# A change to a kernel

A Trainium2 kernel in raw Bass. Each change is traced through the code before it is run; then its result is given, and at the end why.

## The inputs

From the reference program:

~~~python
D_MODEL = 2048
BATCH = 1
SEQ = 512
DEPTH = 1
CHUNK = 64
WINDOW = 128
WIN_CHUNKS = WINDOW // CHUNK
HEAD_DIM = 64
ATTN_WIDTH = D_MODEL // 2
N_Q_HEADS = ATTN_WIDTH // HEAD_DIM
N_KV_HEADS = 2
Q_PER_KV = N_Q_HEADS // N_KV_HEADS
KV_WIDTH = N_KV_HEADS * HEAD_DIM
POOL_WIDTH = D_MODEL - ATTN_WIDTH
POOL_WINDOWS = (2, 4, 8, 16)
N_POOL_GROUPS = len(POOL_WINDOWS)
POOL_GROUP = POOL_WIDTH // N_POOL_GROUPS
MIX_WIDTH = ATTN_WIDTH + POOL_WIDTH
MIX_IN = ATTN_WIDTH + 2 * KV_WIDTH + POOL_WIDTH
N_MEM = 256
X_HEADS = 4
X_HEAD_DIM = 128
X_WIDTH = X_HEADS * X_HEAD_DIM
N_GROUPS = 4
EXPERTS_PER_GROUP = 8
N_EXPERTS = N_GROUPS * EXPERTS_PER_GROUP
TOP_K = 2
D_FF_EXPERT = D_MODEL // 4
MOE_BLOCK = 128
EPS = 1e-6
NEG_INF = -1e30
kernel_name = "hybrid_swa_pool_memxattn_hmoe"
_drawn_inputs = setup_inputs
def setup_inputs(seed: int = 0) -> dict:
    key = jax.random.key(seed)
    ks = jax.random.split(key, 25)
    f32 = jnp.float32
    nrm = lambda k, shape, scale: jax.random.normal(k, shape, f32) * scale
    gain = lambda k, shape: 1.0 + 0.02 * jax.random.normal(k, shape, f32)
    L = DEPTH
    return {
        "x": nrm(ks[0], (BATCH, SEQ, D_MODEL), 1.0),
        "mem": nrm(ks[1], (BATCH, N_MEM, D_MODEL), 1.0),
        "mix_norm_g": gain(ks[2], (L, D_MODEL)),
        "w_in": nrm(ks[3], (L, D_MODEL, MIX_IN), D_MODEL ** -0.5),
        "q_norm_g": gain(ks[4], (L, HEAD_DIM)),
        "k_norm_g": gain(ks[5], (L, HEAD_DIM)),
        "sink_logits": nrm(ks[6], (L, N_Q_HEADS), 0.5),
        "pool_w": nrm(ks[7], (L, N_POOL_GROUPS, POOL_GROUP, POOL_GROUP), POOL_GROUP ** -0.5),
        "pool_scale": gain(ks[8], (L, POOL_WIDTH)),
        "w_out": nrm(ks[9], (L, MIX_WIDTH, D_MODEL), MIX_WIDTH ** -0.5),
        "xattn_norm_g": gain(ks[10], (L, D_MODEL)),
        "mem_norm_g": gain(ks[11], (L, D_MODEL)),
        "xq_w": nrm(ks[12], (L, D_MODEL, X_WIDTH), D_MODEL ** -0.5),
        "xkv_w": nrm(ks[13], (L, D_MODEL, 2 * X_WIDTH), D_MODEL ** -0.5),
        "xq_norm_g": gain(ks[14], (L, X_HEAD_DIM)),
        "xk_norm_g": gain(ks[15], (L, X_HEAD_DIM)),
        "xo_w": nrm(ks[16], (L, X_WIDTH, D_MODEL), X_WIDTH ** -0.5),
        "ffn_norm_g": gain(ks[17], (L, D_MODEL)),
        "router_group_w": nrm(ks[18], (L, D_MODEL, N_GROUPS), D_MODEL ** -0.5),
        "router_group_b": nrm(ks[19], (L, N_GROUPS), 0.01),
        "router_expert_w": nrm(ks[20], (L, N_GROUPS, D_MODEL, EXPERTS_PER_GROUP), D_MODEL ** -0.5),
        "router_expert_b": nrm(ks[21], (L, N_GROUPS, EXPERTS_PER_GROUP), 0.01),
        "expert_w_gate": nrm(ks[22], (L, N_EXPERTS, D_MODEL, D_FF_EXPERT), D_MODEL ** -0.5),
        "expert_w_up": nrm(ks[23], (L, N_EXPERTS, D_MODEL, D_FF_EXPERT), D_MODEL ** -0.5),
        "expert_w_down": nrm(ks[24], (L, N_EXPERTS, D_FF_EXPERT, D_MODEL), D_FF_EXPERT ** -0.5),
    }
def setup_inputs(seed=0):
    import zlib
    import numpy as np
    out = dict(_drawn_inputs(seed))
    spreads = {}
    factors = {'mix_norm_g': 2.712,
     'q_norm_g': 6.319,
     'k_norm_g': 8.0,
     'sink_logits': 3.421,
     'xattn_norm_g': 8.0,
     'mem_norm_g': 5.878,
     'xq_norm_g': 5.533,
     'xk_norm_g': 8.0,
     'router_group_b': 32.384,
     'router_expert_b': 47.192,
     'ffn_norm_g': 8.0}
    for name, (base, spread) in spreads.items():
        noise = np.random.default_rng([zlib.crc32(name.encode()), seed]).standard_normal(out[name].shape)
        drawn = base * np.exp(spread * noise) if base else spread * noise
        out[name] = jnp.asarray(drawn.astype(out[name].dtype))
    for name, factor in factors.items():
        out[name] = (out[name] * factor).astype(out[name].dtype)
    return out
~~~

## The kernel

This version passes the check below. Parts that the changes do not touch are left out, as marked.

~~~python
from contextlib import ExitStack
import concourse.bass as bass
from concourse import mybir
P = 128
F32 = mybir.dt.float32
I32 = mybir.dt.int32
F32R = mybir.dt.float32r
ALU = mybir.AluOpType
ACT = mybir.ActivationFunctionType
AX = mybir.AxisListType.X
ds = bass.ds
D = 2048
S = 512
NT = S // P
KD = D // P
HD = 64
# ... lines 17 to 24 left out
XD = 128
POOLT = 8
NG, EPG = 4, 8
NE = NG * EPG
FF = 512
KF = FF // P
EPS = 1e-6
NEG = -1e30
SLOTS = 64
MORE = -(-S // SLOTS) - 1
NOVER = 2 * ((2 * S // (SLOTS + 1) + 1) // 2)
NBLK = NE + NOVER
TCOL = NBLK + 2
ABSENT = 1024
ROUND = 1.5 * 2.0 ** 29
CHK = 2048
# ... lines 41 to 47 stand in the diff
NCOL = NG + NE
def hybrid_block(nc, x, mem, mix_norm_g, w_in, q_norm_g, k_norm_g, sink_logits, pool_w, pool_scale,
                 w_out, xattn_norm_g, mem_norm_g, xq_w, xkv_w, xq_norm_g, xk_norm_g, xo_w, ffn_norm_g,
                 router_group_w, router_group_b, router_expert_w, router_expert_b,
                 expert_w_gate, expert_w_up, expert_w_down, out):
    hn_dram = nc.dram_tensor("normed_rows", (S, D), F32, kind="Internal").ap()
    with ExitStack() as ctx:
        def sb(name, shape, dt=F32):
            return ctx.enter_context(nc.sbuf_tensor(name, shape, dt))
        def sem(name):
            return ctx.enter_context(nc.semaphore(name))
        with ExitStack() as shared:
            shared.enter_context(nc.sbuf_tensor("slots_0_1", [P, 2 * CHK], F32))
            in_hi = shared.enter_context(nc.sbuf_tensor("w_in_high", [P, 2, KD // 2, P], F32R))
            in_lo = shared.enter_context(nc.sbuf_tensor("w_in_low", [P, 2, KD // 2, P], F32R))
            att_lo = shared.enter_context(nc.sbuf_tensor("attention_low", [P, KD // 2, S], F32R))
# ... lines 64 to 66 left out
        with nc.sbuf_tensor("normed_low", [P, NT, KD, P], F32R) as h_lo:
            pass
        X = sb("residual", [P, NT, D])
        with nc.sbuf_tensor("mix_high", [P, KD, S], F32R) as mix_hi:
            pass
        with ExitStack() as shared:
            shared.enter_context(nc.sbuf_tensor("below_last_y_low", [P, 6144], F32))
            last_lo = shared.enter_context(nc.sbuf_tensor("last_y_low", [P, 4, 512], F32R))
        H = sb("transposed_acts", [P, KD, S])
        with ExitStack() as shared:
            shared.enter_context(nc.sbuf_tensor("below_y", [P, D], F32))
            last_hi = shared.enter_context(nc.sbuf_tensor("last_y_high", [P, 4, 512], F32R))
            y_hi = shared.enter_context(nc.sbuf_tensor("y_high", [P, 4, 512], F32R))
            spread = shared.enter_context(nc.sbuf_tensor("spread", [P, S], F32R))
            shared.enter_context(nc.sbuf_tensor("ramp_of_tokens", [P, S], F32))
            last_spread = shared.enter_context(nc.sbuf_tensor("last_spread", [P, S], F32R))
        with nc.sbuf_tensor("pool_low", [P, KD // 2, S], F32R) as pool_lo:
            pass
        PB = sb("proj_buffer", [P, NCT * S])
        with ExitStack() as shared:
# ... lines 87 to 90 left out
            shared.enter_context(nc.sbuf_tensor("below_block_tokens", [P, 96], F32))
            Bv_r = shared.enter_context(nc.sbuf_tensor("block_tokens", [P, 2 * NT, TCOL], F32R))
        with nc.sbuf_tensor("y_low", [P, 4, 512], F32R) as y_lo:
# ... lines 94 to 109 left out
        cols = sb("slot_columns", [P, 1], I32)
# ... lines 111 to 113 left out
        ps = ctx.enter_context(nc.psum_tensor("ps", [P, 8, 512], F32))
        def slot(s):
            return ring[:, s * CHK:(s + 1) * CHK]
        hs = PB[:, 0:2 * D].rearrange("p (b d) -> p b d", b=2)
# ... lines 118 to 120 left out
        wr = PB[:, 8192:8192 + KD * NCOL].rearrange("p (k c) -> p k c", c=NCOL)
        tri = PB[:, 8768:8896]
        tokf = PB[:, 8960:8960 + TCOL]
        gate = PB[:, 9024:9024 + TCOL]
# ... lines 125 to 130 left out
        vB = PB[:, 4096:5120].rearrange("p (e t c) -> p e t c", e=2, t=NT)
        spare = PB[:, 4096:6144].rearrange("p (t n) -> p t n", n=512)
        Hf = H[:, :, :].rearrange("p k s -> p (k s)")
        PTX = slot(7)[:, 0:1024]
        qn = slot(7)[:, 1024:1536].rearrange("p (h n) -> p h n", n=XD)
        junk = slot(7)[:, 1536:2048]
# ... lines 137 to 142 stand in the diff
        memx = scr[:, 0:4096].rearrange("p (t d) -> p t d", t=2)
        memT = scr[:, 4096:8192].rearrange("p (k m) -> p k m", m=NM)
        sqm = scr[:, 8192:9216]
        rtm = scr[:, 9216:10240]
        bias = scr[:, 0:3072].rearrange("p (h n) -> p h n", n=WIN)
        Ssb = scr[:, 3072:4608].rearrange("p (h n) -> p h n", n=WIN)
# ... lines 149 to 161 left out
        G_MIX, G_XAT, G_MEM, G_FFN = 0, KD, 2 * KD, 3 * KD
        G_POOL = 4 * KD
        G_Q, G_K, G_XQ, G_XK = (G_POOL + POOLT + j for j in range(4))
        landed = [sem(f"landed{s}") for s in range(NSLOT)]
        used = sem("chunks_used")
# ... lines 167 to 268 left out
        xsT_ready = sem("xsT_ready")
        gu_copied = sem("gu_copied")
        gu_turned = sem("gu_turned")
        sil_ready = sem("sil_ready")
        act_ready = sem("act_ready")
        y_act = sem("y_act")
# ... lines 275 to 280 stand in the diff
        stored = sem("stored")
        act_link = sem("act_link")
        dve_link = sem("dve_link")
        pool_link = sem("pool_link")
        xkv_v = xkv_w[0].rearrange("(k p) n -> p k n", p=P)
        w_in_v = w_in[0].rearrange("(k p) n -> p k n", p=P)
# ... lines 287 to 291 left out
        OUT_ORDER = (2, 3, 0, 1)
        for half in range(2):
            for c in range(4):
                early.append((9 + len(early) % 3, xkv_v[:, 4 * c:4 * c + 4, half * XW:(half + 1) * XW], XW))
# ... lines 296 to 299 left out
        for n, ct in enumerate([8] + list(range(8)) + list(range(9, NCT))):
# ... lines 301 to 311 left out
        SEQ_XO = len(early)
        for c in range(4):
            early.append((8 + c, xo_v[:, c:c + 1, :], D))
        UE = SEQ_XO - 1
# ... lines 316 to 318 left out
        early_loads = [sum(1 for e in early if e[0] == s) for s in range(NSLOT)]
# ... lines 320 to 324 left out
        def chunk_landed(eng, n):
            eng.wait_ge(landed[early[n][0]], 16 * (loads_before[n] + 1))
# ... lines 327 to 341 left out
        carve([("m1", (NT, NG + 1)), ("m2", (NT, NG + 1)), ("cand", (NT * (NG + 1), EPG)), ("ti", (NT, NG + 1)),
# ... lines 343 to 346 left out
               ("inside", (NT, NE)), ("beyond", (NT, NE)), ("place", (NT, NE)), ("sel", (2, NT, NE)), ("at", (2, NT)),
# ... lines 348 to 352 left out
        block = ctx.enter_context(nc.Block())
        gate_v = expert_w_gate[0].rearrange("e (p c k) n -> e p c (k n)", c=2, k=8)
        up_v = expert_w_up[0].rearrange("e (p c k) n -> e p c (k n)", c=2, k=8)
        down_v = expert_w_down[0].rearrange("e (p c f) n -> e p c (f n)", c=2, f=2)
        def expert_unit(e, u):
# ... lines 358 to 363 stand in the diff
            return (4, 0, 2, 6, 8, 10)[u]
        def unit(u):
            return ring[:, unit_slot(u) * CHK:(unit_slot(u) + 2) * CHK]
        @block.sync
        def _(sp):
            for t in range(2):
                sp.dma_start(memx[:, t, :], mem[0, t * P:(t + 1) * P, :]).then_inc(mem_in[t], 16)
            for n, (s, src, width) in enumerate(early):
                if n in (2, 3):
                    for t in range(2 * n - 4, 2 * n - 2):
                        sp.dma_start(X[:, t, :], x[0, t * P:(t + 1) * P, :]).then_inc(x_in[t], 16)
                if n == SEQ_OUT + 1:
                    sp.wait_ge(halves_used, HALVES_IN)
                if n == SEQ_OUT + 3:
                    for t in range(NT):
                        sp.dma_start(X[:, t, :], x[0, t * P:(t + 1) * P, :]).then_inc(x_again, 16)
                if n == SEQ_XO:
                    sp.wait_ge(halves_used, HALVES_IN + 32)
                last = [m for m in range(n) if early[m][0] == s]
                if last:
                    sp.wait_ge(used, last[-1] + 1)
                sp.dma_start(slot(s).rearrange("p (k n) -> p k n", n=width), src).then_inc(landed[s], 16)
            for u in range(6):
                if u == 1:
                    sp.wait_ge(used, SEQ_XQ + 2)
                if u == 2:
                    sp.wait_ge(xq_done, NT)
                if u == 3:
                    sp.wait_ge(o_done, 28)
                    sp.wait_ge(parts_done, 32)
                sp.dma_start(unit(u), expert_unit(0, u)).then_inc(landed[unit_slot(u)], 16)
            def load_extra(j):
                at = j % 2 * CHK
                for buf in extra[j]:
                    n = buf.shape[1]
                    sp.dma_start(buf, expert_unit(EXTRA, j // 2)[:, at:at + n]).then_inc(extra_in, 16)
                    at += n
            sp.wait_ge(hn_stored[1], 32)
            sp.wait_ge(h_turned, 56)
            load_extra(0)
            sp.wait_ge(logits_done, 1)
            load_extra(1)
            load_extra(2)
            sp.wait_ge(table_ready, 1)
            load_extra(3)
            def load_units(e, b, which):
                for u in which:
                    sp.wait_ge(used, b * 6 + (UE - 6 + u + 1))
                    sp.dma_start(unit(u), expert_unit(e, u)).then_inc(landed[unit_slot(u)], 16)
            def load_expert(e, b):
                load_units(e, b, range(6))
            for half in range(2):
                for u in range(2):
                    if half == 0:
                        sp.wait_ge(first_used, u + 1)
                    else:
                        sp.wait_ge(used, UE + u + 1)
                    sp.dma_start(unit(u)[:, half * CHK:(half + 1) * CHK], expert_unit(1, u)[:, half * CHK:(half + 1) * CHK]
                                 ).then_inc(landed[unit_slot(u)], 16)
            load_units(1, 1, range(2, 6))
            for b in range(2, EXTRA):
                load_units(b, b, range(6))
# ... lines 426 to 438 stand in the diff
                sp.dma_start(out[0, t * P:(t + 1) * P, side * 1024:(side + 1) * 1024],
                             X[:, t, side * 1024:(side + 1) * 1024]).then_inc(stored, 16)
            sp.wait_ge(stored, 16 * 2 * NT)
        @block.gpsimd
        def _(pool):
# ... lines 444 to 455 left out
            link(g.tensor_scalar(io64[:, :], io[:, :], float(SLOTS), None, ALU.mult))
# ... lines 457 to 463 left out
            for i in range(4 * NT):
                t, b = i // 4, i % 4
                pool.wait_ge(h_hi_ready, i + 1)
                g.tensor_tensor(h_lo[:, t, 4 * b:4 * b + 4, :], whole[:, i % 2, :].rearrange("p (k n) -> p k n", n=P),
                                mix_hi[:, 4 * b:4 * b + 4, t * P:(t + 1) * P].bitcast(F32),
                                ALU.subtract).then_inc(h_lo_ready, 1)
            pool.wait_ge(kx_ready, 2)
            pool.wait_ge(used, 8)
# ... lines 472 to 497 left out
            for h in range(NH):
# ... lines 499 to 502 left out
                g.tensor_scalar(part, part, -slope, None, ALU.mult).then_inc(bias_reset, 1)
            pool.wait_ge(ramp_ready, 1)
            for i in range(8):
# ... lines 506 to 518 left out
                g.tensor_tensor(u, wsum[:, c, 16:528], u, ALU.subtract).then_inc(d_ready, 1)
                pool.wait_ge(d_ready, i + 1)
            pool.wait_ge(used, SEQ_POOL + 1)
# ... lines 522 to 524 left out
            for grp in range(NG):
                pool.dma_start(wr[:, :, grp * EPG:(grp + 1) * EPG],
                               router_expert_w[0, grp].rearrange("(p k) e -> p k e", k=KD)).then_inc(router_in, 16)
            pool.dma_start(wr[:, :, NE:NCOL], router_group_w[0].rearrange("(p k) e -> p k e", k=KD)).then_inc(router_in, 16)
# ... lines 529 to 539 left out
            def gather(pair):
# ... lines 541 to 545 left out
                else:
                    wait_past(pool, xs_turned, turned_)
                    g.tensor_copy(cols[:, 0:1], tokf[:, ds(column, 1)]).then_inc(idx_copied, 1)
# ... lines 549 to 561 left out
            more = pool.value_load(meta[0:1, NOVER:NOVER + 1], min_val=0, max_val=NOVER)
# ... lines 563 to 567 left out
        def _(act):
# ... lines 569 to 589 left out
            def root_of(T):
                act.wait_ge(ssq_done, T + 1)
                a.activation(stat[:, 1, T:T + 1], stat[:, 0, T:T + 1], ACT.Sqrt, bias=eps[:, 0:1],
                             scale=1.0 / D).then_inc(root_done, 1)
# ... lines 594 to 625 left out
            for b in range(2):
                act.wait_ge(xk_ss, b + 1)
                a.activation(rtm[:, b * 512:(b + 1) * 512], ps[:, b, :], ACT.Sqrt, bias=eps[:, 0:1],
                             scale=1.0 / XD).then_inc(xk_root, 1)
# ... lines 630 to 645 left out
            def root(n):
# ... lines 647 to 649 left out
                a.activation(rt[:, n % 2, :], ps[:, (n - 1) % 4, :], ACT.Sqrt, bias=eps[:, 0:1],
                             scale=1.0 / HD).then_inc(q_root, 1)
# ... lines 652 to 701 left out
            def pool_high(m):
                if m < 7:
                    act.wait_ge(pool_done, m + 1)
                else:
                    act.wait_ge(used, SEQ_POOL + 1)
                a.activation(mix_hi[:, 8 + m, :], ps[:, POOL_BANKS[m % 3], :], ACT.Copy,
                             scale=gT[:, G_POOL + m:G_POOL + m + 1]).then_inc(pool_hi_ready, 1)
            def attention_high(i):
# ... lines 710 to 712 left out
                a.activation(mix_hi[:, part[0], part[1]], a_raw[:, part[0], part[1]], ACT.Copy).then_inc(att_hi_ready, 1)
            def weights_high(u):
# ... lines 715 to 719 left out
                a.activation(w_hi[:, (u + 2) % 4], chunk(n, 512)[:, 2 * (u % 2):2 * (u % 2) + 2, :],
                             ACT.Copy).then_inc(w_hi_ready, 1)
# ... lines 722 to 748 left out
            def query_squares(t):
# ... lines 750 to 756 left out
                a.activation(qstat[:, 1, t, :], qstat[:, 0, t, :], ACT.Sqrt, bias=eps[:, 0:1],
                             scale=1.0 / XD).then_inc(xq_root, 1)
# ... lines 759 to 766 left out
            def probs_out(t):
                act.wait_ge(xp_turned, 2 * t + 1)
                a.activation(PTX[:, 0:512], ps[:, 6, :], ACT.Copy).then_inc(xpt_act, 1)
# ... lines 770 to 775 left out
            def scaled_rows(t):
# ... lines 777 to 782 left out
                for m in range(4):
                    k = 4 * ((m + 2) % 4)
                    a.activation(hs[:, t % 2, :].rearrange("q (k p) -> q k p", p=P)[:, k:k + 4, :],
                                 X[:, t, :].rearrange("q (p k) -> q k p", k=KD)[:, k:k + 4, :], ACT.Copy,
                                 scale=stat[:, 2, 10 + t:11 + t]).then_inc(rows_ready, 1)
# ... lines 788 to 810 left out
            a.activation(tri_r[:, :], tri, ACT.Copy).then_inc(rounded_ready, 1)
            a.activation(ones_r[:, :], ones[:, :], ACT.Copy).then_inc(rounded_ready, 1)
            a.activation(M_r[:, NT, :], io[:, 0:NE], ACT.Copy, scale=0.0).then_inc(rounded_ready, 1)
            cross_squares(3)
            root_of(13)
            scaled_rows(3)
            a.activation(sm[:, 4, 0:1], eps[:, 0:1], ACT.Exp)
            act.wait_ge(gmax_done, 1)
# ... lines 819 to 837 stand in the diff
            with act.Fori(1, NE // 2 - 1) as it:
                b = it * 2
                block_act(b, 0)
                block_act(b + 1, 1)
            more = act.value_load(meta[0:1, NOVER:NOVER + 1], min_val=0, max_val=NOVER)
            with act.If(more > 0):
                with act.Fori(NE // 2 - 1, NBLK // 2) as it:
                    b = it * 2
# ... lines 846 to 853 stand in the diff
            links = [0]
            def link(ins):
                links[0] += 1
                ins.then_inc(dve_link, 1)
                dve.wait_ge(dve_link, links[0])
            def wide(ap, *shape):
                return ap.broadcast_to(list(shape))
            def scale_front(T, rows):
# ... lines 862 to 864 left out
                v.tensor_scalar(rows, rows, stat[:, 2, T:T + 1], None, ALU.mult).then_inc(front_scaled, 1)
# ... lines 866 to 868 left out
            def turned(T, dstT, at, gcol):
                for b in range(4):
                    dve.wait_ge(h_turned, T * 4 + b + 1)
                    v.tensor_tensor(dstT[:, 4 * b:4 * b + 4, at:at + P],
                                    ps[:, b, :].rearrange("p (k n) -> p k n", n=P),
                                    wide(gT[:, gcol + 4 * b:gcol + 4 * b + 4].unsqueeze(2), P, 4, P),
                                    ALU.mult).then_inc(hT_ready, 1)
# ... lines 876 to 880 left out
            for t in range(2):
                for b in range(4):
                    dve.wait_ge(h_turned, t * 4 + b + 1)
                    v.tensor_tensor(memT[:, 4 * b:4 * b + 4, t * P:(t + 1) * P],
                                    ps[:, 4 * t + b, :].rearrange("p (k n) -> p k n", n=P),
                                    wide(gT[:, G_MEM + 4 * b:G_MEM + 4 * b + 4].unsqueeze(2), P, 4, P),
                                    ALU.mult).then_inc(hT_ready, 1)
            def rows_turned(t):
                for b in range(4):
# ... lines 890 to 893 left out
                    v.tensor_tensor(whole[:, i % 2, :].rearrange("p (k n) -> p k n", n=P),
                                    ps[:, b, :].rearrange("p (k n) -> p k n", n=P),
                                    wide(gT[:, G_MIX + 4 * b:G_MIX + 4 * b + 4].unsqueeze(2), P, 4, P),
                                    ALU.mult).then_inc(hT_ready, 1)
# ... lines 898 to 904 left out
            for b in range(2):
                dve.wait_ge(xk_root, b + 1)
                link(v.reciprocal(rtm[:, b * 512:(b + 1) * 512], rtm[:, b * 512:(b + 1) * 512]))
                v.scalar_tensor_tensor(out=kx[:, 2 * b:2 * b + 2, :].rearrange("p h n -> p (h n)"),
                                       in0=ps[:, 4 + b, :], scalar=gT[:, G_XK:G_XK + 1],
                                       in1=rtm[:, b * 512:(b + 1) * 512],
                                       op0=ALU.mult, op1=ALU.mult).then_inc(kx_ready, 1)
            rows_turned(3)
            def cut_tile(v_, s, half):
# ... lines 914 to 917 left out
                v.tensor_tensor(in_lo[:, half], raw, in_hi[:, half].bitcast(F32), ALU.subtract).then_inc(w_lo_ready, 1)
# ... lines 919 to 929 left out
            def normed_keys():
# ... lines 931 to 933 left out
                for g in range(2):
                    half = slice(g * HD, (g + 1) * HD)
# ... lines 936 to 945 left out
            def normed_queries(n):
                dve.wait_ge(q_root, n + 1)
                link(v.reciprocal(rt[:, n % 2, :], rt[:, n % 2, :]))
                v.scalar_tensor_tensor(out=proj[:, n - 1, :], in0=ps[:, 4 + (n - 1) % 4, :], scalar=gT[:, G_Q:G_Q + 1],
                                       in1=rt[:, n % 2, :], op0=ALU.mult, op1=ALU.mult).then_inc(q_ready, 1)
# ... lines 951 to 963 left out
            def softmax_top(i):
# ... lines 965 to 970 left out
                for n, j in enumerate(SCORE_BANKS):
                    dve.wait_ge(scores_done, 4 * i + n + 1)
                    v.scalar_tensor_tensor(out=Ssb[:, 2 * j:2 * j + 2, :],
                                           in0=ps[:, j, 0:2 * WIN].rearrange("p (h n) -> p h n", n=WIN),
                                           scalar=HD ** -0.5, in1=bias[:, 8 * g + 2 * j:8 * g + 2 * j + 2, :],
                                           op0=ALU.mult, op1=ALU.add).then_inc(scores_read, 1)
# ... lines 977 to 1198 left out
            v.tensor_tensor(M_r[:, 0:NT, :].rearrange("p t (g e) -> p t g e", e=EPG), of_groups("both"), gh_e,
                            ALU.mult).then_inc(picks, 1)
# ... lines 1201 to 1203 left out
            v.tensor_tensor(r["gs"], L[:, :, NE:NCOL], wide(r["m1"][:, :, NG].unsqueeze(2), P, NT, NG),
                            ALU.subtract).then_inc(gmax_done, 1)
# ... lines 1206 to 1219 left out
            link(v.tensor_tensor(r["place"], r["beyond"], r["inside"], ALU.add))
# ... lines 1221 to 1230 left out
            v.tensor_tensor(Bv_r[:, :, :].rearrange("p (k t) c -> p k t c", k=2), r["one"].rearrange("p (k t) c -> p k t c", k=2),
                            wide(tok[:, :].unsqueeze(1).unsqueeze(3), P, 2, NT, TCOL), ALU.mult).then_inc(block_onehot, 1)
# ... lines 1233 to 1238 left out
            v.tensor_scalar(cols[0:SLOTS, :], ps[0:SLOTS, 4, 0:1], float(ABSENT), None, ALU.add).then_inc(first_ids, 1)
            v.tensor_scalar(cols[SLOTS:P, :], ps[0:SLOTS, 4, 1:2], float(ABSENT), None, ALU.add).then_inc(first_ids, 1)
# ... lines 1241 to 1243 left out
            link(v.tensor_tensor(r["w"][:, 0], r["gg"], r["w"][:, 1], ALU.mult))
            link(v.tensor_tensor(r["w"][:, 1], r["w"][:, 0], r["et"], ALU.mult))
            v.tensor_tensor(r["Bw"], r["one"], wide(r["w"].rearrange("p k t -> p (k t)").unsqueeze(2), P, 2 * NT, TCOL),
                            ALU.mult).then_inc(gates_onehot, 1)
# ... lines 1248 to 1251 left out
            link(v.tensor_scalar(r["ev"][:, NOVER:NOVER + 1], r["upto"][:, NE - 1:NE], 1.0 / SLOTS, None, ALU.mult))
            link(v.tensor_copy(meta, r["ev"][0:1, :]))
            dve.wait_ge(gates_done, 1)
            link(v.tensor_copy(gate[0:SLOTS, :], ps[0:SLOTS, 5, 0:TCOL]))
            v.tensor_copy(gate[SLOTS:P, :], ps[0:SLOTS, 5, 0:TCOL]).then_inc(table_ready, 1)
            def turn_evac(pair):
                for q in range(4):
                    dve.wait_ge(xs_turned, pair * 4 + (q + 1))
                    v.tensor_tensor(xsT[:, 4 * q:4 * q + 4, :],
                                    ps[:, TURN_BANKS[q], :].rearrange("p (k n) -> p k n", n=P),
                                    wide(gF[:, 4 * q:4 * q + 4].unsqueeze(2), P, 4, P),
                                    ALU.mult).then_inc(xsT_ready, 1)
            def add_part_of(i, bank, done, signal):
                t, side = part_of(i)
                dve.wait_ge(part_done, done)
                part = X[:, t, side * 1024:(side + 1) * 1024]
                v.tensor_tensor(part, ps[:, bank:bank + 2, :].rearrange("p b n -> p (b n)"), part,
                                ALU.add).then_inc(signal, 1)
# ... lines 1270 to 1278 stand in the diff
                dve.wait_ge(y_act, b * 2 + (side + 1))
                v.scalar_tensor_tensor(out=low[par * SLOTS:(par + 1) * SLOTS, 2 * side:2 * side + 2, :], in0=ps[rows, 4:6, :],
                                       scalar=gate[rows, ds(b, 1)],
                                       in1=high[par * SLOTS:(par + 1) * SLOTS, 2 * side:2 * side + 2, :].bitcast(F32),
                                       op0=ALU.mult, op1=ALU.subtract).then_inc(y_dve, 1)
            def block_dve(b, par, pair):
                if par == 0 and pair is not None:
                    add_parts(pair * 8 - 8, 0)
                gated(b)
                if par == 0 and pair is not None:
                    add_parts(pair * 8 - 8, 1)
                if par == 1:
                    turn_evac(1 if pair is None else pair + 1)
                    v.tensor_scalar(spread[:, :], tramp, tokf[:, ds(b - 1, 1)], None, ALU.is_equal).then_inc(spread_ready, 1)
                for side in range(2):
                    y_rest(b, par, side, y_hi, y_lo)
# ... lines 1295 to 1308 stand in the diff
            block_dve(0, 0, None)
            block_dve(1, 1, None)
            with dve.Fori(1, NE // 2 - 1) as it:
                b = it * 2
                block_dve(b, 0, it)
                block_dve(b + 1, 1, it)
            more = dve.value_load(meta[0:1, NOVER:NOVER + 1], min_val=0, max_val=NOVER)
            with dve.If(more > 0):
                with dve.Fori(NE // 2 - 1, NBLK // 2) as it:
# ... lines 1318 to 1320 left out
                for half in range(2):
                    add_parts(4 * NBLK - 8, half, last=True)
            with dve.If(more < 1):
                last_blocks()
        @block.tensor
        def _(pe):
            mm, turn = nc.tensor.matmul, nc.tensor.transpose
# ... lines 1328 to 1330 left out
            def turn_tile(T, rows, first):
# ... lines 1332 to 1338 left out
            def memory_keys(c):
                chunk_landed(pe, c)
                w = chunk(c, XW)
                for kk in range(4):
                    k = 4 * c + kk
                    for f in range(XH):
                        ins = mm(ps[:, 4 + f // 2, (f % 2) * NM:(f % 2 + 1) * NM], w[:, kk, f * P:(f + 1) * P],
                                 memT[:, k, :], start=(k == 0 and f % 2 == 0), stop=(k == KD - 1),
                                 skip_group_check=True)
                ins.then_inc(used, 1)
            def memory_values(c):
# ... lines 1350 to 1356 left out
                ins.then_inc(used, 1)
# ... lines 1358 to 1371 left out
            for b in range(2):
                mm(ps[:, b, :], ones[:, :], sqm[:, b * 512:(b + 1) * 512], start=True, stop=True).then_inc(xk_ss, 1)
# ... lines 1374 to 1380 left out
            def col_tile(n, bank, between=None):
                for half in range(2):
                    pe.wait_ge(w_hi_ready, n * 2 + (half + 1))
                    pe.wait_ge(w_lo_ready, n * 2 + (half + 1))
                    for kk in range(KD // 2):
                        k = half * (KD // 2) + kk
                        high_k = mix_hi[:, k, :].rearrange("p (t n) -> p t n", n=P)
                        for part, (w_, h_) in enumerate(((in_hi, high_k), (in_hi, h_lo[:, :, k, :]), (in_lo, high_k))):
                            ins = mm(ps[:, bank, :].rearrange("p (t n) -> p t n", n=P), w_[:, half, kk, :], h_, start=(k == 0 and part == 0),
                                     stop=(k == KD - 1 and part == 2))
                            if half == 1 and kk == 0 and part == 0:
                                ins.then_inc(used, 1)
# ... lines 1393 to 1395 left out
            def head_sums(n, bank, b):
                pe.wait_ge(q_sq, n + 1)
                mm(ps[:, bank, :], blk[:, :], sq[:, b, :], start=True, stop=True).then_inc(q_ss, 1)
# ... lines 1399 to 1413 left out
            def scores(i):
                t, g = i // 2, i % 2
                for m in (0, 4, 1, 5, 2, 6, 3, 7):
                    hp = slice(m // 4 * HD, (m // 4 + 1) * HD)
                    for at, n, col in WINDOW[m % 2]:
                        ins = mm(ps[:, m // 2, (m % 2) * WIN + at:(m % 2) * WIN + at + n],
                                 proj[hp, 4 * g + m % 4, t * P:(t + 1) * P],
                                 kdup[hp, g, t * P + col:t * P + col + n], start=True, stop=True,
                                 skip_group_check=True)
# ... lines 1423 to 1486 left out
            def out_products(n, t, u):
                c, half = OUT_ORDER[u // 2 % 4], u % 2
# ... lines 1489 to 1578 left out
            def xvalues(t):
# ... lines 1580 to 1585 left out
                for h in range(XH):
                    for m in range(2):
                        ins = mm(ps[:, 3, h * P:(h + 1) * P], vx[:, m, h * P:(h + 1) * P],
                                 PTX[:, (2 * h + m) * P:(2 * h + m + 1) * P], start=(m == 0), stop=(m == 1),
                                 skip_group_check=True)
# ... lines 1591 to 1669 left out
            mm(ps[:, 5, 0:(NT + 1) * NE], tri_r[:, :], M_r[:, :, :].rearrange("p t e -> p (t e)"), start=True, stop=False,
               skip_group_check=True)
            for t in range(NT):
                later = NT - t
                ins = mm(ps[:, 5, (t + 1) * NE:(NT + 1) * NE].rearrange("p (t e) -> p t e", e=NE), ones_r[:, :],
                         M_r[:, t, :].unsqueeze(1).broadcast_to([P, later, NE]), start=False, stop=(t == NT - 1),
                         skip_group_check=True)
# ... lines 1677 to 1689 left out
            def turn_rows(pair):
                rows = pair * 16 + 16
                if not isinstance(pair, int):
                    rows = pe.to_reg(rows)
                pe.wait_ge(gathered, rows)
# ... lines 1695 to 1699 left out
            def expert_landed(b, u):
                s = unit_slot(u)
                if isinstance(b, int) and b == EXTRA and u < 2:
                    pe.wait_ge(extra_in, 16 * 5)
                else:
                    loads = 1
                    if u < 2 and not (isinstance(b, int) and b < 1):
                        loads += 1
                    if u < 2 and not (isinstance(b, int) and b < EXTRA):
                        loads -= 1
                    pe.wait_ge(landed[s], b * 16 + 16 * (early_loads[s] + loads))
            def gate_up_weights(b, u, kk):
                if isinstance(b, int) and b == EXTRA and u < 2:
                    parts = extra[2 * u + kk // 4]
                    each = 4 // len(parts)
                    return parts[kk % 4 // each].rearrange("p (k n) -> p k n", n=FF)[:, kk % each, :]
                return unit(u).rearrange("p (k n) -> p k n", n=FF)[:, kk, :]
            def spread_matmuls(i, bank, onehot, high, low, start=True, stop=True):
                t, side = part_of(i)
                for y in (high, low):
                    for n in range(2):
                        ins = mm(ps[:, bank + n, :], onehot[:, t * P:(t + 1) * P], y[:, 2 * side + n, :],
                                 start=(start and y is high), stop=(stop and y is low))
                return ins
            def spread_parts(before, half, last=False):
                for i in range(4 * half, 4 * half + 4):
                    if i >= 2:
                        if last:
                            pe.wait_ge(sum_ready, i - 1)
                        else:
                            pe.wait_ge(part_added, before + (i - 1))
                    spread_matmuls(i, (6, 2)[i % 2], spread, y_hi, y_lo).then_inc(part_done, 1)
            def last_pair(blocks):
                pe.wait_ge(y_dve, 2 * blocks)
# ... lines 1734 to 1752 stand in the diff
                                ins.then_inc(used, 1)
            def turn_gu(b):
                pe.wait_ge(gu_copied, b + 1)
# ... lines 1756 to 1768 stand in the diff
                        ins = mm(ps[half, 4 + n % 2, :], act_t[:, f * SLOTS:(f + 1) * SLOTS],
                                 w[:, n * 512:(n + 1) * 512], start=(f == 0), stop=(f == KF - 1), skip_group_check=True)
                    if f % 2 == 1:
                        ins.then_inc(used, 1)
            def block_pe(b, par, pair):
                gate_up(b, par)
                if par == 1:
                    if pair is not None:
                        pe.wait_ge(part_added, pair * 8)
                    turn_rows(1 if pair is None else pair + 1)
                behind = par == 0 and pair is not None
                if behind:
                    pe.wait_ge(y_dve, b * 2)
                    pe.wait_ge(spread_ready, pair)
                    spread_parts(pair * 8 - 8, 0)
                turn_gu(b)
                if behind:
                    spread_parts(pair * 8 - 8, 1)
# ... lines 1787 to 1818 stand in the diff
            block_pe(1, 1, None)
            block_pe(2, 0, 1)
            block_pe(3, 1, 1)
            with pe.Fori(2, NE // 2 - 1) as it:
                b = it * 2
                block_pe(b, 0, it)
                block_pe(b + 1, 1, it)
            more = pe.value_load(meta[0:1, NOVER:NOVER + 1], min_val=0, max_val=NOVER)
            with pe.If(more > 0):
                with pe.Fori(NE // 2 - 1, NBLK // 2) as it:
# ... lines 1829 to 1832 left out
            with pe.If(more < 1):
                last_blocks()
_INS = ['x', 'mem', 'mix_norm_g', 'w_in', 'q_norm_g', 'k_norm_g', 'sink_logits', 'pool_w', 'pool_scale', 'w_out',
        'xattn_norm_g', 'mem_norm_g', 'xq_w', 'xkv_w', 'xq_norm_g', 'xk_norm_g', 'xo_w', 'ffn_norm_g',
        'router_group_w', 'router_group_b', 'router_expert_w', 'router_expert_b', 'expert_w_gate',
        'expert_w_up', 'expert_w_down']
_OUTS = [((1, S, D), 'float32')]
# ... lines 1840 to 1857 left out
~~~

## The check

Each version is built for the chip and then run in the instruction-level simulator with its race detector on. The run must end, and the outputs must be finite and agree with the reference within bounds. A version can fail by a data race, a semaphore race, a deadlock, NaN or inf, wrong values, a read of memory that it has not written, or a refusal by the build. The simulator fills memory that was never written with NaN and refuses most reads of bytes that still belong to an earlier tile.

## Change 1, to the kernel above

~~~diff
--- before.py
+++ after.py
@@ -41,7 +41,7 @@
 TURN_BANKS = (2, 3, 6, 7)
 POOL_BANKS = (4, 6, 7)
 SCORE_BANKS = (0, 2, 1, 3)
-LAST_BANKS = (6, 2, 0)
+LAST_BANKS = (6, 2, 4)
 NSLOT = 12
 EXTRA = 3
 NA = 4
@@ -137,6 +137,7 @@
         xsT = Hf[:, 0:KD * P].rearrange("p (k n) -> p k n", n=P)
         extra = [[PB[:, 2048:4096]], [Hf[:, 4096:6144]], [Hf[:, 6144:8192]], [Hf[:, 3072:4096], PB[:, 7168:8192]]]
         act_t = Hf[:, 2048:2048 + KF * SLOTS]
+        last_act_t = Hf[:, 3072:3072 + KF * SLOTS]
         sil = Hf[:, 2304:2304 + KF * SLOTS]
         gu = Hf[:, 2560:2560 + FF]
         scr = ring[:, NA * CHK:NSLOT * CHK]
@@ -275,6 +276,7 @@
         y_dve = sem("y_dve")
         tramp_ready = sem("token_ramp_ready")
         spread_ready = sem("spread_ready")
+        last_down = sem("last_down_half_done")
         part_done = sem("part_done")
         part_added = sem("part_added")
         sum_ready = sem("sum_ready")
@@ -358,6 +360,9 @@
             if u < 4:
                 return (gate_v, up_v)[u % 2][ds(e, 1), :, u // 2, :].rearrange("e p m -> p (e m)")
             return down_v[ds(e, 1), :, u - 4, :].rearrange("e p m -> p (e m)")
+        LAST_UNITS = [(e, u) for e in (NE - 2, NE - 1) for u in range(4)]
+        LAST_UNITS += [(e, u) for e in (NE - 2, NE - 1) for u in (4, 5)]
+        last_down_v = expert_w_down[0, NE - 1].rearrange("(p f) n -> p f n", f=KF)
         def part_of(i):
             return i % NT, i // NT
         def unit_slot(u):
@@ -426,13 +431,26 @@
             load_units(EXTRA + 1, EXTRA, range(2))
             load_units(EXTRA, EXTRA, range(2, 6))
             load_units(EXTRA + 1, EXTRA + 1, range(2, 6))
-            with sp.Fori(EXTRA + 2, NE) as b:
+            with sp.Fori(EXTRA + 2, NE - 2) as b:
                 load_expert(b, b)
             more = sp.value_load(meta[0:1, NOVER:NOVER + 1], min_val=0, max_val=NOVER)
             with sp.If(more > 0):
+                with sp.Fori(NE - 2, NE) as b:
+                    load_expert(b, b)
                 with sp.Fori(0, NOVER) as j:
                     e = sp.value_load(meta[0:1, ds(j, 1)], min_val=0, max_val=NE - 1)
                     load_expert(e, j + NE)
+            with sp.If(more < 1):
+                for k, (e, u) in enumerate(LAST_UNITS):
+                    s = unit_slot(k % 6)
+                    sp.wait_ge(used, (NE - 2) * 6 + (UE - 6 + k + 1))
+                    if e < NE - 1 or u < 4:
+                        sp.dma_start(unit(k % 6), expert_unit(e, u)).then_inc(landed[s], 16)
+                        continue
+                    cols = unit(k % 6).rearrange("p (f n) -> p f n", n=1024)
+                    for rows in ((slice(0, KF),) if u == 4 else (slice(0, 2), slice(2, KF))):
+                        sp.dma_start(cols[:, rows, :], last_down_v[:, rows, (u - 4) * 1024:(u - 3) * 1024]
+                                     ).then_inc(landed[s], 16)
             for i in range(2 * NT):
                 t, side = part_of(i)
                 sp.wait_ge(sum_ready, i + 1)
@@ -819,19 +837,23 @@
             a.activation(rq["eg"], rq["gs"], ACT.Exp).then_inc(gexp_done, 1)
             act.wait_ge(top_done, 1)
             a.activation(rq["et"], rq["dt"], ACT.Exp).then_inc(texp_done, 1)
-            def block_act(b, par, high=y_hi):
-                act.wait_ge(used, b * 6 + (UE + 4))
+            def gate_act(b, units=4):
+                act.wait_ge(used, b * 6 + (UE + units))
                 a.activation(gu.rearrange("q (f p) -> q f p", p=P), ps[:, 0, :].rearrange("q (p f) -> q f p", f=KF),
                              ACT.Copy).then_inc(gu_copied, 1)
                 act.wait_ge(gu_turned, b + 1)
                 wait_past(act, act_ready, b)
                 a.activation(sil.rearrange("p (f n) -> p f n", n=SLOTS), guT[:, :, 0:SLOTS],
                              ACT.Silu).then_inc(sil_ready, 1)
-                act.wait_ge(used, b * 6 + (UE + 6))
+            def down_act(b, par, high=y_hi, units=6):
+                act.wait_ge(used, b * 6 + (UE + units))
                 for side in range(2):
                     rows = slice(side * SLOTS, (side + 1) * SLOTS)
                     a.activation(high[par * SLOTS:(par + 1) * SLOTS, 2 * side:2 * side + 2, :], ps[rows, 4:6, :], ACT.Copy,
                                  scale=gate[rows, ds(b, 1)]).then_inc(y_act, 1)
+            def block_act(b, par):
+                gate_act(b)
+                down_act(b, par)
             act.wait_ge(table_ready, 1)
             block_act(0, 0)
             block_act(1, 1)
@@ -846,8 +868,15 @@
                     block_act(b, 0)
                     block_act(b + 1, 1)
             with act.If(more < 1):
-                block_act(NE - 2, 0, last_hi)
-                block_act(NE - 1, 1, last_hi)
+                gate_act(NE - 2)
+                gate_act(NE - 1, units=2)
+                down_act(NE - 2, 0, last_hi, units=10)
+                for half in range(2):
+                    act.wait_ge(last_down, half + 1)
+                    for side in range(2):
+                        rows = slice(side * SLOTS, (side + 1) * SLOTS)
+                        a.activation(last_hi[SLOTS:P, 2 * half + side, :], ps[rows, half, :], ACT.Copy,
+                                     scale=gate[rows, NE - 1:NE]).then_inc(y_act, 1)
         @block.vector
         def _(dve):
             v = nc.vector
@@ -1270,9 +1299,9 @@
             def add_parts(added, half, last=False):
                 for i in range(4 * half, 4 * half + 4):
                     add_part_of(i, (6, 2)[i % 2], added + (i + 1), sum_ready if last else part_added)
-            def gated(b):
+            def gated(b, dst=act_t):
                 dve.wait_ge(sil_ready, b + 1)
-                v.tensor_tensor(act_t.rearrange("p (f n) -> p f n", n=SLOTS), sil.rearrange("p (f n) -> p f n", n=SLOTS),
+                v.tensor_tensor(dst.rearrange("p (f n) -> p f n", n=SLOTS), sil.rearrange("p (f n) -> p f n", n=SLOTS),
                                 guT[:, :, SLOTS:2 * SLOTS], ALU.mult).then_inc(act_ready, 1)
             def y_rest(b, par, side, high, low):
                 rows = slice(side * SLOTS, (side + 1) * SLOTS)
@@ -1295,14 +1324,32 @@
             def last_blocks():
                 b, added = NE - 2, 4 * NE - 16
                 v.tensor_scalar(last_spread[:, :], tramp, tokf[:, b:b + 1], None, ALU.is_equal).then_inc(spread_ready, 1)
-                for par in range(2):
-                    gated(b + par)
-                    add_part_of(3 + 2 * par, 6, added + 2 * par + 1, part_added)
-                    add_part_of(4 + 2 * par, 2, added + 2 * par + 2, part_added)
+                def part_before(i):
+                    add_part_of(i, (6, 2)[i % 2], added + i + 1, part_added)
+                for i in range(3):
+                    part_before(i)
+                gated(b)
+                for i in range(3, 7):
+                    part_before(i)
+                gated(b + 1, last_act_t)
+                part_before(7)
+                for side in range(2):
+                    y_rest(b, 0, side, last_hi, last_lo)
+                def last_rest(half):
                     for side in range(2):
-                        y_rest(b + par, par, side, last_hi, last_lo)
-                for i in range(2 * NT):
-                    add_part_of(i, LAST_BANKS[i % 3], added + 4 + i + 1, sum_ready)
+                        rows = slice(side * SLOTS, (side + 1) * SLOTS)
+                        dve.wait_ge(y_act, 2 * NE - 2 + 2 * half + side + 1)
+                        v.scalar_tensor_tensor(out=last_lo[SLOTS:P, 2 * half + side, :], in0=ps[rows, half, :],
+                                               scalar=gate[rows, NE - 1:NE],
+                                               in1=last_hi[SLOTS:P, 2 * half + side, :].bitcast(F32),
+                                               op0=ALU.mult, op1=ALU.subtract).then_inc(y_dve, 1)
+                def last_part(i):
+                    add_part_of(i, LAST_BANKS[i % 3], added + 8 + i + 1, sum_ready)
+                last_rest(0)
+                last_part(0)
+                last_rest(1)
+                for i in range(1, 2 * NT):
+                    last_part(i)
             dve.wait_ge(table_ready, 1)
             dve.wait_ge(tramp_ready, 1)
             turn_evac(0)
@@ -1734,19 +1781,23 @@
                 pe.wait_ge(spread_ready, blocks // 2)
                 for half in range(2):
                     spread_parts(0, half, last=True)
-            def gate_up(b, par):
+            def gate_up(b, par, place=None, between=None):
                 if par == 0:
                     pe.wait_ge(xsT_ready, b * 2 + 4)
                 wait_past(pe, gu_copied, b)
                 for c in range(2):
+                    if c == 1 and between is not None:
+                        between()
                     for kk in range(8):
                         k = 8 * c + kk
                         for side in range(2):
-                            u = 2 * c + side
+                            e, u = b, 2 * c + side
+                            if place is not None:
+                                e, u = NE - 2 + (place + u) // 6, (place + u) % 6
                             if kk == 0:
-                                expert_landed(b, u)
+                                expert_landed(e, u)
                             ins = mm(ps[side * SLOTS:(side + 1) * SLOTS, 0, :], xsT[:, k, par * SLOTS:(par + 1) * SLOTS],
-                                     gate_up_weights(b, u, kk), start=(k == 0), stop=(k == KD - 1), skip_group_check=True)
+                                     gate_up_weights(e, u, kk), start=(k == 0), stop=(k == KD - 1), skip_group_check=True)
                             if isinstance(b, int) and b == 0 and c == 0 and kk == 3:
                                 ins.then_inc(first_used, 1)
                             if kk == 7:
@@ -1756,13 +1807,15 @@
                 for f in range(KF):
                     ins = turn(guT[:, f, :], gu[:, f * P:(f + 1) * P], ident[:, :])
                 ins.then_inc(gu_turned, 1)
-            def down(b):
+            def down(b, place=None):
                 pe.wait_ge(act_ready, b + 1)
                 wait_past(pe, y_dve, b * 2)
                 for f in range(KF):
-                    u = 4 + f // 2
+                    e, u = b, 4 + f // 2
+                    if place is not None:
+                        e, u = NE - 2 + (place + f // 2) // 6, (place + f // 2) % 6
                     if f % 2 == 0:
-                        expert_landed(b, u)
+                        expert_landed(e, u)
                     w = unit(u)[:, f % 2 * D:(f % 2 + 1) * D]
                     for n in (0, 2, 1, 3):
                         half = slice(n // 2 * SLOTS, (n // 2 + 1) * SLOTS)
@@ -1787,32 +1840,48 @@
                 down(b)
             def last_blocks():
                 b, added = NE - 2, 4 * NE - 16
-                for par in range(2):
-                    gate_up(b + par, par)
-                    if par == 0:
-                        pe.wait_ge(y_dve, 2 * b)
-                        pe.wait_ge(spread_ready, b // 2)
-                    pe.wait_ge(part_added, added + 2 * par - 1)
-                    spread_matmuls(3 + 2 * par, 6, spread, y_hi, y_lo).then_inc(part_done, 1)
-                    turn_gu(b + par)
-                    pe.wait_ge(part_added, added + 2 * par)
-                    spread_matmuls(4 + 2 * par, 2, spread, y_hi, y_lo).then_inc(part_done, 1)
-                    down(b + par)
-                for i in range(3):
-                    if i < 2:
-                        pe.wait_ge(part_added, added + 3 + i)
-                    spread_matmuls(i, LAST_BANKS[i], spread, y_hi, y_lo, stop=False)
-                pe.wait_ge(spread_ready, b // 2 + 1)
+                def part_before(i):
+                    pe.wait_ge(part_added, added + i - 1)
+                    spread_matmuls(i, (6, 2)[i % 2], spread, y_hi, y_lo).then_inc(part_done, 1)
+                def first_parts():
+                    pe.wait_ge(y_dve, 2 * b)
+                    pe.wait_ge(spread_ready, b // 2)
+                    part_before(0)
+                    part_before(1)
+                def next_parts():
+                    part_before(4)
+                    part_before(5)
+                gate_up(b, 0, place=0, between=first_parts)
+                part_before(2)
+                turn_gu(b)
+                part_before(3)
+                gate_up(b + 1, 1, place=4, between=next_parts)
+                part_before(6)
+                pe.wait_ge(act_ready, b + 1)
+                turn_gu(b + 1)
+                part_before(7)
+                down(b, place=8)
+                pe.wait_ge(act_ready, NE)
+                for half in range(2):
+                    for f in range(KF):
+                        if f == 0:
+                            expert_landed(NE - 1, 4 + half)
+                        if half == 1 and f == 2:
+                            pe.wait_ge(landed[unit_slot(5)], (NE - 1) * 16 + 16 * (early_loads[unit_slot(5)] + 2))
+                        w = unit(4 + half)[:, f * 1024:(f + 1) * 1024]
+                        for side in range(2):
+                            ins = mm(ps[side * SLOTS:(side + 1) * SLOTS, half, :], last_act_t[:, f * SLOTS:(f + 1) * SLOTS],
+                                     w[:, side * 512:(side + 1) * 512], start=(f == 0), stop=(f == KF - 1),
+                                     skip_group_check=True)
+                    ins.then_inc(last_down, 1)
+                pe.wait_ge(spread_ready, NE // 2)
+                pe.wait_ge(part_added, added + 8)
                 for i in range(2 * NT):
-                    side = part_of(i)[1]
                     if i >= 3:
                         pe.wait_ge(sum_ready, i - 2)
-                    if i == 7:
-                        spread_matmuls(i, LAST_BANKS[i % 3], spread, y_hi, y_lo, stop=False)
                     if i % NT == 0:
-                        pe.wait_ge(y_dve, 2 * b + 2 + side + 1)
-                    spread_matmuls(i, LAST_BANKS[i % 3], last_spread, last_hi, last_lo,
-                                   start=(3 <= i < 7)).then_inc(part_done, 1)
+                        pe.wait_ge(y_dve, 2 * NE - 2 + 2 * (i // NT) + 2)
+                    spread_matmuls(i, LAST_BANKS[i % 3], last_spread, last_hi, last_lo).then_inc(part_done, 1)
             keep_busy(8)
             turn_rows(0)
             block_pe(0, 0, None)
~~~

### Trace

1. The diff, hunk by hunk.
- `LAST_BANKS` becomes (6, 2, 4): PSUM bank pairs 6-7, 2-3, 4-5.
- `last_act_t` is Hf columns 3072 to 3328.
- A new semaphore, `last_down`.
- `LAST_UNITS` and `last_down_v` are new; `last_down_v` is a view of expert 31's down weights.
- The sync loop stops at NE-2. The no-overflow branch issues 12 units, the last one (k=11) as two DMAs on one `landed[s]`.
- The scalar block is split into `gate_act` and `down_act`. Its tail reads banks 0 and 1 and writes `last_hi`, counting `y_act`.
- Vector: `gated(b, dst)`, reordered parts, `last_rest`, `last_part`.
- Tensor: `place` and `between` in `gate_up`, `place` in `down`, and a new last down phase.

2. Load order against use. `LAST_UNITS` gives k=0..3 (30, u0..3), k=4..7 (31, u0..3), k=8,9 (30, u4,5), k=10,11 (31, u4,5). Load k waits for `used` >= UE+180+k-5, so for unit k-6 to be consumed. `gate_up(b, 0, place=0)` consumes k 0..3, `gate_up(b + 1, 1, place=4)` consumes k 4..7, and `down(b, place=8)` consumes k 8,9. For k=11 the wait is UE+186, which means k=5 was consumed. The slot reuse is sound.

3. Landing counts. With `place`, k=6 gives e = 30+6//6 = 31 and u=0, and the load sits in `unit(0)`. `expert_landed(31, 0)` asks for 31*16 + 16*(early_loads+1): one load per slot for each expert index. k=4 gives e=30, u=4, the fifth slot pair, where expert 31's u0 was placed. Counts and places agree.

4. Scalar waits. `gate_act(NE - 1, units=2)` waits for UE+186+2 = UE+188, eight units of the tail, which is all of expert 31's gate and up. `down_act(NE - 2, 0, last_hi, units=10)` waits for UE+190, after k=9. Both are correct.

5. Reuse of `guT`, `gu` and `act_t`. Does `turn_gu(31)` overwrite `guT` while `gated(30)` reads it? `pe.wait_ge(act_ready, b + 1)` stands before it, with value 31. `gu` is rewritten only after the scalar engine has seen `gu_turned` >= 31. `gated(31)` writes `last_act_t`, so `down(30)` can read `act_t` undisturbed. Columns 3072 to 3328 do overlap `extra[3]`, but that holds a chunk of expert 3, consumed long before, with block 30's chain of waits behind it. `gu` ends at 2560+512 = 3072, so there is no overlap.

6. Parts before the last pair. added = 112, and pairs 1..14 give 14*8 = 112. `part_before(i)` waits for 112+i-1, so part i-2 of the same bank has been read. The vector engine does parts 0,1,2, `gated(30)`, 3..6, `gated(31)`, 7. The tensor engine issues 0,1, then 2, `turn_gu(30)`, 3, half of gate_up(31), 4,5, then 6, `turn_gu(31)`, 7. Part 4 needs 115 (parts 0..2), part 6 needs 117 (parts 0..4), and `gated(31)` needs only `turn_gu(31)`, which stands after part 6 on the tensor queue. No cycle appears. `first_parts` waits for `spread_ready` >= 15, which pairs 1..15 supply.

7. Banks in the tail. The last down writes banks 0 and 1 after `pe.wait_ge(act_ready, NE)`. `gated(31)` follows the Silu, and that follows the copy of bank 0, so both banks' earlier readers are finished if `guT` is in bank 1; the line that places `guT` is left out, but `act_ready` covers its readers wherever it is. Does part i=2 into bank 4 run over `down(30)`'s result? At i=0 the tensor engine waits for `y_dve` >= 62+2 = 64. Block 30 ends at 62 on that in-order queue, so banks 4 and 5 have been read. Banks 6 and 2 are covered by `part_added` >= 120.

8. Tail counts and layout. `y_act` is 62 after block 30; the four new activations give 63..66, and `last_rest` waits for 62+2*half+side+1. `y_dve` ends at 66, as i=4 needs. `last_part(0)` needs 64, given by `last_rest(0)` before it, so there is no deadlock. Output column block 2*half+side holds columns half*1024+side*512, and `(p f)` matches `(p c f)` with f = 2c+f'. While the vector engine reads side 0 of a bank the scalar engine may read side 1; these are rows 0-63 against 64-127, different quadrants, which the Trainium skill's PSUM page allows.

9. The split load at k=11. For `u == 5` the sync queue issues `cols[:, 0:2, :]` and `cols[:, 2:4, :]` one after the other, each `.then_inc(landed[s], 16)`, with no wait between. Let B be the slot's count before them, B = 31*16 + 16*early_loads. The tensor engine first runs `expert_landed(NE - 1, 5)`, which waits for B+16, then reads rows f=0,1 of `w`. Only at f=2 does it wait for B+32. Can the second DMA's increments meet the first wait? Both copies are in flight together on the 16 DMA engines. The Trainium skill's DMA page says completion is not FIFO per issuing engine, and that two DMAs in flight on one semaphore can fill a count before the earlier has fully landed. So B+16 can be reached with parts of both, and the matmul of f=0 reads bytes still being written.

10. Does something else order the two? The `used` wait precedes both; nothing lies between them. Elsewhere in the printed code, pieces that share a semaphore are waited for at their total (`extra_in` at 16*5, `stored` at 16*2*NT), or the next load waits for use of the last one. Separate `mem_in[t]` and `x_in[t]` serve tiles loaded back to back. The intermediate wait here has no such cover. Unit k=10 is one DMA on another slot and is clean.

11. Weighing. Schedule, counts, banks and layout of the rewritten tail hold. The one open fault is the intermediate wait on `landed[unit_slot(5)]`, which two unordered DMAs can satisfy. It is met whenever the no-overflow branch runs. The forecast is a semaphore race, reported at that wait; the remaining doubt is whether the detector treats two DMAs of one queue as ordered.

Verdict before the run: it fails with a semaphore race (chance of passing: 30 in 100).

### Result

The version failed with a semaphore race.

~~~text
SemaphoreRace: PE (I-6849) waits for semaphore $110 landed10 >= 576, which can be met by SP (I-403) (incremented it to 576) and also by SP (I-404) (incremented it to 592): on hardware the wait may pass after either.
~~~

## Trying a fix

Step 9 found this fault: B+16 is the 576 awaited on `landed10`, and the two SP increments, to 576 and 592, are its two `cols` copies. The second needs its own count; `extra_in`, settled at 80 since block 3, supplies one without another semaphore.

~~~diff
--- before.py
+++ after.py
@@ -451,5 +451,5 @@
                     for rows in ((slice(0, KF),) if u == 4 else (slice(0, 2), slice(2, KF))):
                         sp.dma_start(cols[:, rows, :], last_down_v[:, rows, (u - 4) * 1024:(u - 3) * 1024]
-                                     ).then_inc(landed[s], 16)
+                                     ).then_inc(extra_in if rows.start else landed[s], 16)
             for i in range(2 * NT):
                 t, side = part_of(i)
@@ -1868,5 +1868,5 @@
                             expert_landed(NE - 1, 4 + half)
                         if half == 1 and f == 2:
-                            pe.wait_ge(landed[unit_slot(5)], (NE - 1) * 16 + 16 * (early_loads[unit_slot(5)] + 2))
+                            pe.wait_ge(extra_in, 16 * 6)
                         w = unit(4 + half)[:, f * 1024:(f + 1) * 1024]
                         for side in range(2):
~~~

Only the first copy can now bring `landed10` to 576, and `extra_in` reaches 96 only after all six of its loads. Its sixth increment follows a `used` wait that block 3's wait for 80 precedes, so that wait stays sound. The risks are a use of `extra_in` in a line left out, or a fault of the reordered tail that the first message hid; the printed counts and banks speak against the latter. Chance of passing: 86 in 100.

The patched version passed the check.

The run confirms that with the second copy on `extra_in` the race is gone and no other fault shows; the patched version was not run on a chip. The patch cures the fault: each wait now counts only copies that must have landed. It gives up nothing of the change, since rows 0 and 1 are still used before the rest is awaited. Waiting for the total before f = 0 would have mended it too, without that early start.

## Why change 1 failed

The rule comes from the message: when DMAs share a semaphore, an increment that a wait does not count must not be able to help meet it, so it has to be ordered after the wait or after the increments that the wait counts. Before the change each whole unit was one DMA, and the two halves of expert 1's first units were waited for at their total: `expert_landed` adds one to `loads` for the second half. The Trainium skill's DMA page reports stale partitions on trn2 from this pattern, so a chip could read stale rows too.

The trace in hindsight. The forecast before the run of change 1 was right, and step 9 decided it.

Two side remarks are false. Step 3's "one load per slot for each expert index" holds only as a total for units 0 and 1: expert 1 brought two loads to each of their slots' semaphores, and expert 3 none, since its pieces count on `extra_in`. The count in step 3 is still right. Step 6 says `spread_ready` >= 15 is a count "which pairs 1..15 supply". The increments come from the first pair, called with None, and from the loop's pairs 1 to 14, fifteen in all; the last pair's own increment is the one for `last_spread`. The wait is still met.

The result settles step 11's doubt: the detector does not treat the completion increments of these two DMAs of one queue as ordered. Step 7 notes that the line placing `guT` is left out and does not rest on it. The patched version's pass bears out step 11 on the rest of the tail, as far as the check goes.

To carry over. When DMAs share a semaphore, as after a change that splits one load so that a consumer can start on the first piece, check for each wait below the total that every increment it does not count is ordered after the wait or after the increments that it counts.
